# A change to a kernel

A Trainium2 kernel in raw Bass. Each change is traced through the code before it is run; then its result is given, and at the end why.

## The inputs

From the reference program:

~~~python
D_MODEL = 1024
BATCH = 1
SEQ = 1024
DEPTH = 1
DEC_BATCH = 8
DEC_SEQ = 16
PAST_LEN = 256
CHUNK = 64
EPS = 1e-6
NEG_INF = -1e30
N_HEADS_A = 8
N_KV_A = 2
GROUP_A = N_HEADS_A // N_KV_A
HEAD_DIM_A = 64
WINDOW = 128
WIN_CHUNKS = WINDOW // CHUNK
BAND = (WIN_CHUNKS + 1) * CHUNK
N_HEADS_B = 4
DK_B = 128
DV_B = 256
Q_A = N_HEADS_A * HEAD_DIM_A
KV_A = N_KV_A * HEAD_DIM_A
Q_B = N_HEADS_B * DK_B
V_B = N_HEADS_B * DV_B
D_IN = Q_A + 2 * KV_A + 2 * Q_B + 2 * V_B + 2 * D_MODEL
SPLITS = (Q_A,
          Q_A + KV_A,
          Q_A + 2 * KV_A,
          Q_A + 2 * KV_A + Q_B,
          Q_A + 2 * KV_A + 2 * Q_B,
          Q_A + 2 * KV_A + 2 * Q_B + V_B,
          Q_A + 2 * KV_A + 2 * Q_B + 2 * V_B)
N_KEYS = 128
N_EXPERTS = N_KEYS * N_KEYS
PEER_HEADS = 8
PEER_QDIM = 256
PEER_HALF = PEER_QDIM // 2
PEER_TOPK = 16
PEER_BLOCK = 128
kernel_name = 'streaming_swa_retention_peer_step'
_drawn_inputs = setup_inputs
def setup_inputs(seed: int = 0) -> dict:
    key = jax.random.key(seed)
    ks = jax.random.split(key, 20)
    f32 = jnp.float32
    def nrm(k, shape, scale):
        return jax.random.normal(k, shape, f32) * scale
    return {
        'x_prompt': nrm(ks[0], (BATCH, SEQ, D_MODEL), 1.0),
        'x_sample': nrm(ks[1], (DEC_BATCH, DEC_SEQ, D_MODEL), 1.0),
        'cache_swa_k': nrm(ks[2], (DEPTH, DEC_BATCH, WINDOW, N_KV_A, HEAD_DIM_A), 1.0),
        'cache_swa_v': nrm(ks[3], (DEPTH, DEC_BATCH, WINDOW, N_KV_A, HEAD_DIM_A), 1.0),
        'state_ret': nrm(ks[4], (DEPTH, DEC_BATCH, N_HEADS_B, DK_B, DV_B), 0.5),
        'norm_mix': 1.0 + nrm(ks[5], (DEPTH, D_MODEL), 0.01),
        'w_in': nrm(ks[6], (DEPTH, D_MODEL, D_IN), D_MODEL ** -0.5),
        'b_gate': nrm(ks[7], (DEPTH, 2 * D_MODEL), 0.02),
        'attn_sinks': nrm(ks[8], (DEPTH, N_HEADS_A), 0.5),
        'w_branch_a': nrm(ks[9], (DEPTH, Q_A, D_MODEL), Q_A ** -0.5),
        'w_branch_b': nrm(ks[10], (DEPTH, V_B, D_MODEL), V_B ** -0.5),
        'w_out': nrm(ks[11], (DEPTH, D_MODEL, D_MODEL), D_MODEL ** -0.5),
        'norm_ffn': 1.0 + nrm(ks[12], (DEPTH, D_MODEL), 0.01),
        'peer_w_q': nrm(ks[13], (DEPTH, D_MODEL, PEER_HEADS * PEER_QDIM), D_MODEL ** -0.5),
        'peer_sub_k1': nrm(ks[14], (DEPTH, N_KEYS, PEER_HALF), PEER_HALF ** -0.5),
        'peer_sub_k2': nrm(ks[15], (DEPTH, N_KEYS, PEER_HALF), PEER_HALF ** -0.5),
        'peer_u': nrm(ks[16], (DEPTH, N_EXPERTS, D_MODEL), D_MODEL ** -0.5),
        'peer_v': nrm(ks[17], (DEPTH, N_EXPERTS, D_MODEL), PEER_HEADS ** -0.5),
        'norm_final': 1.0 + nrm(ks[18], (D_MODEL,), 0.01),
    }
def setup_inputs(seed=0):
    import zlib
    import numpy as np
    out = dict(_drawn_inputs(seed))
    spreads = {}
    factors = {'norm_mix': 3.317,
     'b_gate': 5.9,
     'attn_sinks': 33.064,
     'norm_ffn': 12.088,
     'norm_final': 33.398}
    for name, (base, spread) in spreads.items():
        noise = np.random.default_rng([zlib.crc32(name.encode()), seed]).standard_normal(out[name].shape)
        drawn = base * np.exp(spread * noise) if base else spread * noise
        out[name] = jnp.asarray(drawn.astype(out[name].dtype))
    for name, factor in factors.items():
        out[name] = (out[name] * factor).astype(out[name].dtype)
    return out
~~~

## The kernel

This version passes the check below. Parts that the changes do not touch are left out, as marked.

~~~python
import math
from contextlib import ExitStack
import concourse.bass as bass
import numpy as np
from concourse import mybir
P = 128
D = 1024
KT = D // P
SEQ, DEC_B, DEC_S = 1024, 8, 16
NB = 1 + SEQ // P
CHUNK, WINDOW, EPS, NEG = 64, 128, 1e-6, -1e30
HA, KV, GRP, HD = 8, 2, 4, 64
# ... lines 13 to 16 left out
NKEY, PH, TOPK = 128, 8, 16
NEXP = NKEY * NKEY
NK = PH * TOPK
RING = 16
LOW = -3.0e38
LOG_DECAY = [math.log1p(-(2.0 ** (-5.0 - h))) for h in range(HB)]
f32 = mybir.dt.float32
u32 = mybir.dt.uint32
ALU = mybir.AluOpType
ACT = mybir.ActivationFunctionType
AX = mybir.AxisListType
def shape_tables():
# ... lines 29 to 34 left out
    row = np.arange(P)
# ... lines 36 to 47 left out
    t = {
        "ident": np.eye(P), "alibi": alibi, "alibi_s": alibi_s, "intra": intra, "intra_s": intra_s,
        "into": np.broadcast_to(into[None], (P, HB, P)), "into_s": np.broadcast_to(into_s[None], (P, HB, P)),
        "out_dec": out, "out_dec_s": out_s, "iota16": np.broadcast_to(np.arange(TOPK)[None, :], (P, TOPK)),
    }
    return {n: np.ascontiguousarray(a.reshape(P, -1).astype(np.float32)) for n, a in t.items()}
class Steps:
    def __init__(self, eng, sem, base=0):
        self.eng, self.sem, self.base, self.n = eng, sem, base, 0
    def did(self, ins):
        ins.then_inc(self.sem, 1)
        self.n += 1
    def settle(self):
# ... lines 61 to 66 stand in the diff
    with ctx:
        def sb(stack, name, shape, dt=f32):
            return stack.enter_context(nc.sbuf_tensor(name, shape, dt))
        def sem(name):
            return ctx.enter_context(nc.semaphore(name))
        def dram(name, shape, dt=f32):
            return nc.dram_tensor(name, shape, dt, kind="Internal").ap()
        z_d = dram("z_d", (NB * P, D_IN))
        x1_d = dram("x1_d", (NB * P, D))
        h2_d = dram("h2_d", (NB * P, D))
        idx_d = dram("idx_d", (NB * P, NK), u32)
        gate_d = dram("gate_d", (NB * P, NK))
        ps = ctx.enter_context(nc.psum_tensor("ps", [P, 8, 512], f32))
        ident = sb(ctx, "ident", [P, P])
        s_const = sem("s_const")
        def bank(b, n=1):
            return ps[:, b:b + n, :].rearrange("p b n -> p (b n)")
        def rows(ap, blk):
            return ap[bass.ds(blk * P, P), :] if not isinstance(blk, int) else ap[blk * P:(blk + 1) * P, :]
        s_xt, s_x, s_g = sem("s_xt"), sem("s_x"), sem("s_g")
        s_w = [sem(f"s_w{i}") for i in range(2)]
        s_ssq, s_ms, s_sq, s_rstd, s_xg = sem("s_ssq"), sem("s_ms"), sem("s_sq"), sem("s_rstd"), sem("s_xg")
        s_mm = sem("s_mm")
        s_zact, s_zdve = sem("s_zact"), sem("s_zdve")
        s_zst = [sem(f"s_zst{i}") for i in range(2)]
        s_zfree = [sem(f"s_zfree{i}") for i in range(2)]
        s_pool, s_sp = sem("s_pool"), sem("s_sp")
        AB = 6
        with ExitStack() as a:
# ... lines 96 to 100 left out
            ssq = sb(a, "ssq", [P, NB])
# ... lines 102 to 105 left out
            with nc.Block() as block:
                @block.sync
                def _(sp):
                    sp.dma_start(gm[:], t["norm_mix"]).then_inc(s_g, 16)
                    for k in range(KT):
                        sp.dma_start(xg[:, k, :], t["x_t"][k * P:(k + 1) * P, :]).then_inc(s_xt, 16)
                    sp.dma_start(xn[:], t["x"].rearrange("(b p) d -> p b d", p=P)).then_inc(s_x, 16)
                    sp.dma_start(ident[:], t["ident"]).then_inc(s_const, 16)
                    sp.sem_inc(s_zfree[0], 1)
                    sp.sem_inc(s_zfree[1], 1)
                    with sp.Fori(0, WT // 2) as i:
                        for p in range(2):
                            sp.wait_ge(s_zact, NB * i + (5 if p == 0 else 9) + AB // 2)
                            sp.sem_inc(s_sp, 1)
                            sp.wait_ge(s_zdve, NB * i + (4 if p == 0 else 9) + AB // 2)
                            sp.sem_inc(s_sp, 1)
                            sp.dma_start(z_t[:, :, bass.ds((2 * i + p) * WC, WC)], zo[:, p]).then_inc(s_zst[p], 16)
                            sp.wait_ge(s_zst[p], 16 * i + 16)
                            sp.sem_inc(s_zfree[p], 1)
                @block.gpsimd
                def _(g):
                    for p in range(2):
                        g.dma_start(w[:, p].rearrange("p k c -> p (k c)"), t["w_in"][p * P:(p + 1) * P, :]).then_inc(s_w[p], 16)
                    with g.Fori(1, WT // 2) as i:
                        for p in range(2):
                            g.wait_ge(s_mm, NB * (2 * i + p - 1))
                            g.sem_inc(s_pool, 1)
                            g.dma_start(w[:, p].rearrange("p k c -> p (k c)"),
                                        t["w_in"][bass.ds((2 * i + p) * P, P), :]).then_inc(s_w[p], 16)
                @block.scalar
                def _(act):
                    act.wait_ge(s_x, 16)
                    for b in range(NB):
                        if b >= 2:
                            act.wait_ge(s_ssq, b - 1)
                        S.activation(junk[:, b % 2, :], xn[:, b, :], ACT.Square, accum_out=ssq[:, b:b + 1]).then_inc(s_ssq, 1)
                    act.wait_ge(s_ms, 1)
                    S.activation(rstd[:], ssq[:], ACT.Sqrt).then_inc(s_sq, 1)
                    act.wait_ge(s_rstd, 1)
                    act.sem_inc(s_zact, AB // 2)
                    with act.Fori(0, WT // 2) as i:
                        for n in range(0, 2 * NB, 2):
                            if n in (0, 10):
                                act.wait_ge(s_zfree[n // NB], i + 1)
                            act.wait_ge(s_mm, 2 * NB * i + n + 1)
                            S.activation(zo[:, n // NB, n % NB, :], ps[:, n % AB, 0:WC], ACT.Copy,
                                         scale=rstd[:, n % NB:n % NB + 1]).then_inc(s_zact, 1)
                @block.vector
                def _(v):
                    v.wait_ge(s_g, 16)
                    for k in range(KT):
                        v.wait_ge(s_xt, 16 * KT)
# ... lines 158 to 172 left out
                def _(pe):
                    pe.wait_ge(s_xg, KT)
                    with pe.Fori(0, WT // 2) as i:
                        for n in range(2 * NB):
                            p, b = n // NB, n % NB
                            if b == 0:
                                pe.wait_ge(s_w[p], 16 * i + 16)
                            pe.wait_ge(s_zdve if n % 2 else s_zact, NB * i + n // 2 + 1)
                            for k in range(KT):
                                mm = T.matmul(ps[:, n % AB, 0:WC], xg[:, k, b * P:(b + 1) * P], w[:, p, k, :],
                                              start=(k == 0), stop=(k == KT - 1))
                            mm.then_inc(s_mm, 1)
# ... lines 185 to 191 left out
        s_vstep, s_qbd, s_tab = sem("b_dve_step"), sem("b_qbd"), sem("b_prompt_tables")
        with ExitStack() as b_:
            Z = sb(b_, "Z", [P, D_IN])
            X = sb(b_, "X", [P, D])
# ... lines 196 to 237 left out
            c_ = ExitStack()
# ... lines 239 to 354 left out
                V.tensor_tensor(X[:], X[:], bank(6, 2), ALU.add).then_inc(s["x1"], 1)
# ... lines 356 to 361 left out
            with nc.Block() as block:
                @block.sync
                def _(sp):
# ... lines 365 to 413 left out
                def _(pe):
# ... lines 415 to 492 left out
                def _(act):
# ... lines 494 to 496 left out
                    S.activation(kbT[:].rearrange("p h n -> p (h n)"), bank(2), ACT.Copy).then_inc(s["qkv"], 1)
                    act_exps(act, 0, WINDOW + DEC_S)
                    act.wait_ge(s["pt"], 1)
                    S.activation(PT[:, :, 0, :], bank(0, 2).rearrange("p (b n) -> p b n", b=DEC_B), ACT.Copy).then_inc(s["ptc"], 1)
                    act_tail(act, 0)
                    with act.Fori(1, NB) as blk:
                        act.wait_ge(s["t1"], blk + 1)
                        S.activation(qaT[:].rearrange("p h n -> p (h n)"), bank(0), ACT.Copy)
                        S.activation(kbT[:].rearrange("p h n -> p (h n)"), bank(2), ACT.Copy).then_inc(s["qkv"], 1)
                        act_exps(act, blk, 2 * P)
                        act.wait_ge(s["pt"], blk + 1)
                        S.activation(PT[:, 0:4].rearrange("p h c n -> p (h c n)"), bank(0, 2), ACT.Copy).then_inc(s["ptc"], 1)
                        act_tail(act, blk)
                @block.vector
                def _(v):
# ... lines 512 to 520 left out
                    V.tensor_copy(qbT[:].rearrange("p h n -> p (h n)"), bank(1)).then_inc(s_qbd, 1)
# ... lines 522 to 524 left out
                    V.tensor_tensor(diag, bank(1).rearrange("p (h b n) -> p h b n", h=HB, b=DEC_B),
                                    into_s[:].rearrange("p h (b n) -> p h b n", b=DEC_B), ALU.mult).then_inc(s_qm, 1)
# ... lines 527 to 540 left out
                    V.tensor_copy(PT[0:DEC_S, :, 1, :], ps[0:DEC_S, 2:4, :].rearrange("p c (b n) -> p (c b) n", n=P)).then_inc(s["ptc"], 1)
                    v.wait_ge(s["oat"], 1)
                    V.tensor_copy(oaT[:].rearrange("p j n -> p (j n)"), bank(4)).then_inc(s["oatc"], 1)
                    v.wait_ge(s["st"], 1)
                    V.tensor_tensor(atm[:].rearrange("p h n -> p (h n)"), bank(5), intra_s[:].rearrange("p h n -> p (h n)"), ALU.mult).then_inc(s["atm"], 1)
                    v.wait_ge(s["ro"], 1)
                    for h in range(HB):
                        v.wait_ge(s_smm, h + 1)
                        V.scalar_tensor_tensor(st_s[:, h].rearrange("p b n -> p (b n)"), st_s[:, h].rearrange("p b n -> p (b n)"),
                                               math.exp(DEC_S * LOG_DECAY[h]), bank(0, 4), ALU.mult, ALU.add).then_inc(s_supd, 1)
# ... lines 551 to 556 left out
                    with v.Fori(1, NB) as blk:
                        step = Steps(v, s_vstep, 1 + (blk - 1) * DVE_B)
# ... lines 559 to 566 left out
                        V.tensor_copy(qbT[:].rearrange("p h n -> p (h n)"), bank(1))
                        V.tensor_copy(kaT[:, 1], ps[:, 3, 0:P]).then_inc(s["qkv"], 1)
                        v.wait_ge(s["scores"], blk + 1)
                        sc = ps[:, 4:8, :].rearrange("p b (h n) -> p (b h) n", h=2)
                        V.scalar_tensor_tensor(Pr[:, :, P:], sc[:, :, P:], HD ** -0.5, alibi[:, :, P:], ALU.mult, ALU.add)
                        V.scalar_tensor_tensor(Pr[:, :, 0:P], sc[:, :, 0:P], HD ** -0.5, alibi_c[:], ALU.mult, ALU.add).then_inc(s["sm_s"], 1)
                        dve_softmax(v, blk, 2 * P, sink[:], step)
                        dve_probs(v, blk, 2 * P)
                        v.wait_ge(s["pt"], blk + 1)
                        V.tensor_copy(PT[:, 4:8].rearrange("p h c n -> p (h c n)"), bank(2, 2)).then_inc(s["ptc"], 1)
                        v.wait_ge(s["st"], blk + 1)
                        V.tensor_tensor(atm[:].rearrange("p h n -> p (h n)"), bank(5), intra[:].rearrange("p h n -> p (h n)"), ALU.mult).then_inc(s["atm"], 1)
                        v.wait_ge(s["oat"], blk + 1)
                        V.tensor_copy(oaT[:].rearrange("p j n -> p (j n)"), bank(4)).then_inc(s["oatc"], 1)
                        V.tensor_copy(kaT[:, 0], kaT[:, 1])
                        V.tensor_copy(va[:, 0], va[:, 1])
                        V.tensor_copy(alibi_c[:], alibi[:, :, 0:P]).then_inc(s["keep"], 1)
                        v.wait_ge(s["kvp"], blk)
                        for h in range(HB):
                            q = V.scalar_tensor_tensor(st[:, h, :], st[:, h, :], math.exp(P * LOG_DECAY[h]),
                                                       ps[:, 2 + h // 2, (h % 2) * DV:(h % 2 + 1) * DV], ALU.mult, ALU.add)
# ... lines 588 to 596 stand in the diff
            io = sb(c_, "io", [P, TOPK])
            H = sb(c_, "H", [P, D])
            hT = sb(c_, "hT", [P, KT, P])
            Q = sb(c_, "Q", [P, 16, P])
            qT = sb(c_, "qT", [P, 16, P])
            SC = sb(c_, "SC", [P, 16, NKEY])
            VV = sb(c_, "VV", [P, 16, TOPK])
            II = sb(c_, "II", [P, 16, TOPK], u32)
            IF = sb(c_, "IF", [P, 16, TOPK])
            CA = sb(c_, "CA", [P, PH, TOPK * TOPK])
            BV = sb(c_, "BV", [P, PH, TOPK])
            BP = sb(c_, "BP", [P, PH, TOPK], u32)
            AU = sb(c_, "AU", [P, 2, NK], u32)
            AF = sb(c_, "AF", [P, 2, NK])
            I12 = sb(c_, "I12", [P, 2, NK])
# ... lines 612 to 860 stand in the diff
    i = {n: np.asarray(a) for n, a in inputs.items()}
    x = np.concatenate([i["x_sample"].reshape(P, D), i["x_prompt"].reshape(SEQ, D)], 0)
    pair = [h for j in range(GRP) for h in (j, GRP + j)]
    w_in = i["w_in"][0]
    w_in = np.concatenate([w_in[:, :HA * HD].reshape(D, HA, HD)[:, pair].reshape(D, HA * HD), w_in[:, HA * HD:]], 1)
    sinks = i["attn_sinks"][0]
    a = {
        "x": x, "x_t": x.T,
        "w_in": w_in.reshape(KT, P, WT, WC).transpose(2, 1, 0, 3).reshape(WT * P, KT * WC),
        "norm_mix": i["norm_mix"][0].reshape(KT, P).T,
        "b_gate": i["b_gate"], "norm_ffn": i["norm_ffn"], "norm_final": i["norm_final"].reshape(1, D),
        "sinks": sinks.reshape(1, HA), "sinks_rows": np.repeat(sinks, DEC_S).reshape(P, 1),
        "cache_kt": i["cache_swa_k"].reshape(DEC_B * WINDOW, P).T,
# ... lines 874 to 877 left out
        "peer_w_q": i["peer_w_q"][0], "sub_k1t": i["peer_sub_k1"][0].T, "sub_k2t": i["peer_sub_k2"][0].T,
        "peer_u": i["peer_u"][0], "peer_v": i["peer_v"][0],
# ... lines 880 to 895 left out
~~~

## The check

Each version is built for the chip and then run in the instruction-level simulator with its race detector on. The run must end, and the outputs must be finite and agree with the reference within bounds. A version can fail by a data race, a semaphore race, a deadlock, NaN or inf, wrong values, a read of memory that it has not written, or a refusal by the build. The simulator fills memory that was never written with NaN and refuses most reads of bytes that still belong to an earlier tile. The race detector takes semaphore waits and drains, with what follows from them, as order. Queue order serves between TensorE's matmuls and transposes, except in the row-tile case below; on another engine it does not order a compute instruction's write after an earlier compute instruction's read, whatever the distance. It also counts as data races, when nothing orders them, two engines on one PSUM bank and 32-partition quadrant, reads included; two matmuls from different row tiles of one tiling mode into one bank and quadrant; and two Pool instructions in which different Q7 cores both read or both write the same 16 partitions, the cores being counted from each operand's start partition. A wait on an engine's compute instruction covers its earlier compute instructions. Most reads of SBUF or PSUM bytes last written under another tensor's name are refused, padding included.

## Change 1, to the kernel above

~~~diff
--- before.py
+++ after.py
@@ -61,6 +61,7 @@
         self.eng.wait_ge(self.sem, self.base + self.n)
 DVE_B = 2
 DVE_C = 15
+STEPS_C = 1 + (NB - 1) * DVE_B
 def trunk_kernel(nc, t, o):
     V, S, G, T = nc.vector, nc.scalar, nc.gpsimd, nc.tensor
     ctx = ExitStack()
@@ -588,9 +589,13 @@
                         q.then_inc(s["stn"], 1)
                         dve_tail(v, blk, step)
                         assert step.n == DVE_B, step.n
-        names = "hld ht htc q qc qt qtc sc scc v1 cand b2 ab abf i1 idxf idx gd ge gs gr gate gst".split()
-        c = {n: sem("c_" + n) for n in names}
-        s_cw, s_cgate = sem("c_weights"), sem("c_gate_steps")
+        c = {n: sem("c_" + n) for n in "hld ht hcp htc q qc qt qtc sc scc v1 cand b2 ab abf idxf idx gd ge gsum gr gate".split()}
+        d = {n: sem("d_" + n) for n in "x1 nf freed gelu act wgt accz y ssq ms sq r yo yst ixl ixd pool gtc".split()}
+        s_cw, s_cgate = sem("c_weights"), sem("c_carry")
+        s_ring = [sem(f"d_ring{i}") for i in range(RING)]
+        UG = NK // PH
+        ORDER = [("u", 0)] + [x for g in range(1, PH) for x in (("u", g), ("v", g - 1))] + [("v", PH - 1)]
+        USES = 2 * NK // RING
         with ExitStack() as c_:
             wq = sb(c_, "wq", [P, KT, PH * 256])
             kt = sb(c_, "kt", [P, 2, NKEY])
@@ -612,249 +617,279 @@
             IX = sb(c_, "IX", [P, NK], u32)
             GT = sb(c_, "GT", [P, PH, TOPK])
             GS = sb(c_, "GS", [P, PH])
+            ring = sb(c_, "ring", [P, RING, D])
+            X1 = sb(c_, "X1", [P, D])
+            H2 = sb(c_, "H2", [P, D])
+            IXD = sb(c_, "IXD", [P, NK], u32)
+            GD = sb(c_, "GD", [P, NK])
+            DOT = sb(c_, "DOT", [P, NK])
+            GE = sb(c_, "GE", [P, NK])
+            WG = sb(c_, "WG", [P, NK])
+            ACC = sb(c_, "ACC", [P, 2, D])
+            nf = sb(c_, "nf", [P, D])
+            m4 = sb(c_, "m4", [P, 4])
+            def pe_keys(pe, blk):
+                pe.wait_ge(c["hld"], 16 * blk + 16)
+                pe.wait_ge(c["v1"], blk + 1)
+                for k in range(KT):
+                    mm = T.transpose(ps[:, k // 4, (k % 4) * P:(k % 4 + 1) * P], H[:, k * P:(k + 1) * P], ident[:])
+                mm.then_inc(c["ht"], 1)
+                pe.wait_ge(c["htc"], blk + 1)
+                for n in range(4):
+                    for k in range(KT):
+                        mm = T.matmul(bank(4 + n), hT[:, k, :], wq[:, k, n * 512:(n + 1) * 512], start=(k == 0), stop=(k == KT - 1))
+                    mm.then_inc(c["q"], 1)
+                pe.wait_ge(c["qc"], 2 * blk + 2)
+                for n in range(16):
+                    mm = T.transpose(ps[:, n // 4, (n % 4) * P:(n % 4 + 1) * P], Q[:, n, :], ident[:])
+                mm.then_inc(c["qt"], 1)
+                pe.wait_ge(c["qtc"], 2 * blk + 2)
+                for n in range(16):
+                    mm = T.matmul(ps[:, 4 + n // 4, (n % 4) * P:(n % 4 + 1) * P], qT[:, n, :], kt[:, n % 2, :], start=True, stop=True)
+                mm.then_inc(c["sc"], 1)
+            def act_keys_first(act, blk):
+                act.wait_ge(c["ht"], blk + 1)
+                S.activation(hT[:].rearrange("p k n -> p (k n)"), bank(0, 2), ACT.Copy).then_inc(c["htc"], 1)
+                act.wait_ge(c["q"], 4 * blk + 2)
+                S.activation(Q[:, 0:8].rearrange("p k n -> p (k n)"), bank(4, 2), ACT.Copy).then_inc(c["qc"], 1)
+            def act_keys_second(act, blk):
+                act.wait_ge(c["q"], 4 * blk + 4)
+                S.activation(Q[:, 8:16].rearrange("p k n -> p (k n)"), bank(6, 2), ACT.Copy).then_inc(c["qc"], 1)
+                act.wait_ge(c["qt"], blk + 1)
+                for i in range(2):
+                    S.activation(qT[:, 8 * i:8 * i + 8].rearrange("p k n -> p (k n)"), bank(2 * i, 2), ACT.Copy).then_inc(c["qtc"], 1)
+                act.wait_ge(c["sc"], blk + 1)
+                act.wait_ge(c["scc"], blk + 1)
+                S.activation(SC[:].rearrange("p k n -> p (k n)"), bank(4, 4), ACT.Copy).then_inc(c["v1"], 1)
+            def act_gates(act, blk):
+                act.wait_ge(c["gd"], blk + 1)
+                S.activation(GT[:], GT[:], ACT.Exp).then_inc(c["ge"], 1)
+            def act_gelu(act, blk, grp):
+                act.wait_ge(d["act"], PH * blk + grp + 1)
+                cols = slice(grp * UG, (grp + 1) * UG)
+                S.activation(GE[:, cols], DOT[:, cols], ACT.Gelu_apprx_tanh).then_inc(d["gelu"], 1)
+            def act_norm(act, blk):
+                act.wait_ge(d["y"], blk + 1)
+                S.activation(ACC[:, 1], ACC[:, 0], ACT.Square, accum_out=m4[:, 0:1]).then_inc(d["ssq"], 1)
+                act.wait_ge(d["ms"], blk + 1)
+                S.activation(m4[:, 2:3], m4[:, 1:2], ACT.Sqrt).then_inc(d["sq"], 1)
+            def pool_gathers(g, blk):
+                g.wait_ge(d["ixd"], blk + 1)
+                g.sem_inc(d["pool"], 1)
+                for n in range(2 * NK):
+                    kind, grp = ORDER[n // UG]
+                    if n % 4 == 0:
+                        g.wait_ge(d["freed"], 2 * NK * blk + n + 4)
+                        g.sem_inc(d["pool"], 1)
+                    if (kind, n % UG) == ("u", 0) and grp == PH - 1:
+                        g.wait_ge(d["ixl"], blk + 1)
+                        g.sem_inc(d["pool"], 1)
+                    k = grp * UG + n % UG
+                    gather = g.indirect_dma_start(ring[:, n % RING, :], None, t["peer_u"] if kind == "u" else t["peer_v"],
+                                                  bass.IndirectOffsetOnAxis(ap=IXD[:, k:k + 1], axis=0))
+                    gather.then_inc(s_ring[n % RING], 16)
+            def carry(v):
+                v.sem_inc(s_cgate, 1)
+            def dve_maxima(vals, src, lo, n, step):
+                for i in range(n):
+                    q = V.max(vals[:, i, lo:lo + 8], src[:, i, :])
+                step.did(q)
+            def dve_places(pos, vals, src, lo, n):
+                for i in range(n):
+                    q = V.max_index(pos[:, i, lo:lo + 8], vals[:, i, lo:lo + 8], src[:, i, :])
+                return q
+            def dve_replace(vals, src, n, step):
+                for i in range(n):
+                    q = V.match_replace(src[:, i, :], vals[:, i, 0:8], src[:, i, :], LOW)
+                step.did(q)
+            PARTS = 20
+            def dve_keys(part, v, blk, step):
+                if part == 0:
+                    v.wait_ge(c["v1"], blk + 2)
+                elif part in (6, 11):
+                    v.wait_ge(c["cand"] if part == 6 else c["b2"], blk + 1)
+                elif part == 5:
+                    v.wait_ge(c["scc"], blk + 2)
+                elif part == 12:
+                    v.wait_ge(c["abf"], blk + 1)
+                elif part != 19:
+                    step.settle()
+                if part < 11:
+                    carry(v)
+                oh = CA[:].rearrange("p h (k i) -> p (h k) i", i=TOPK)
+                oh4 = CA[:].rearrange("p h (k i) -> p h k i", i=TOPK)
+                if part in (0, 3):
+                    dve_maxima(VV, SC, 0 if part == 0 else 8, 16, step)
+                elif part == 1:
+                    step.did(dve_places(II, VV, SC, 0, 16))
+                elif part == 2:
+                    dve_replace(VV, SC, 16, step)
+                elif part == 4:
+                    dve_places(II, VV, SC, 8, 16).then_inc(c["scc"], 1)
+                elif part == 5:
+                    step.did(V.tensor_copy(IF[:], II[:]))
+                    V.tensor_tensor(CA[:].rearrange("p h (i j) -> p h i j", i=TOPK),
+                                    VV[:, 0::2, :].unsqueeze(3).to_broadcast([P, PH, TOPK, TOPK]),
+                                    VV[:, 1::2, :].unsqueeze(2).to_broadcast([P, PH, TOPK, TOPK]), ALU.add).then_inc(c["cand"], 1)
+                elif part in (6, 9):
+                    dve_maxima(BV, CA, 0 if part == 6 else 8, PH, step)
+                elif part == 7:
+                    step.did(dve_places(BP, BV, CA, 0, PH))
+                elif part == 8:
+                    dve_replace(BV, CA, PH, step)
+                elif part == 10:
+                    dve_places(BP, BV, CA, 8, PH).then_inc(c["b2"], 1)
+                elif part == 11:
+                    v.wait_ge(d["gtc"], blk + 1)
+                    V.tensor_tensor(GT[:], BV[:], BV[:, :, 0:1].to_broadcast([P, PH, TOPK]), ALU.subtract).then_inc(c["gd"], 1)
+                    bp = BP[:].rearrange("p h k -> p (h k)")
+                    V.tensor_scalar(AU[:, 0], bp, 4, None, ALU.logical_shift_right)
+                    V.tensor_scalar(AU[:, 1], bp, 15, None, ALU.bitwise_and).then_inc(c["ab"], 1)
+                    v.wait_ge(c["ab"], blk + 1)
+                    V.tensor_copy(AF[:], AU[:]).then_inc(c["abf"], 1)
+                elif part in (12, 15):
+                    step.did(V.tensor_tensor(oh, AF[:, (part - 12) // 3, :].unsqueeze(2).to_broadcast([P, NK, TOPK]),
+                                             io[:].unsqueeze(1).to_broadcast([P, NK, TOPK]), ALU.is_equal))
+                elif part in (13, 16):
+                    step.did(V.tensor_tensor(oh4, oh4, IF[:, (part - 13) // 3::2, :].unsqueeze(2).to_broadcast([P, PH, TOPK, TOPK]), ALU.mult))
+                elif part in (14, 17):
+                    step.did(V.tensor_reduce(I12[:, (part - 14) // 3, :], oh, op=ALU.add, axis=AX.X))
+                elif part == 18:
+                    V.scalar_tensor_tensor(I12[:, 0, :], I12[:, 0, :], float(NKEY), I12[:, 1, :], ALU.mult, ALU.add).then_inc(c["idxf"], 1)
+                    v.wait_ge(c["idxf"], blk + 1)
+                    V.tensor_copy(IX[:], I12[:, 0, :]).then_inc(c["idx"], 1)
+                elif part == 19:
+                    v.wait_ge(c["ge"], blk + 1)
+                    V.tensor_reduce(GS[:], GT[:], op=ALU.add, axis=AX.X).then_inc(c["gsum"], 1)
+                    v.wait_ge(c["gsum"], blk + 1)
+                    V.reciprocal(GS[:], GS[:]).then_inc(c["gr"], 1)
+                    v.wait_ge(c["gr"], blk + 1)
+                    V.tensor_tensor(GT[:], GT[:], GS[:].unsqueeze(2).to_broadcast([P, PH, TOPK]), ALU.mult).then_inc(c["gate"], 1)
+            def dve_hand_over(v, blk):
+                v.wait_ge(c["hld"], 16 * blk + 16)
+                V.tensor_copy(H2[:], H[:]).then_inc(c["hcp"], 1)
+                v.wait_ge(c["gate"], blk + 1)
+                V.tensor_copy(GD[:], GT[:].rearrange("p h k -> p (h k)")).then_inc(d["gtc"], 1)
+            def dve_hand_over_places(v, blk):
+                v.wait_ge(c["idx"], blk + 1)
+                V.tensor_copy(IXD[:, 0:NK - UG], IX[:, 0:NK - UG]).then_inc(d["ixd"], 1)
+            def dve_hand_over_last_places(v):
+                V.tensor_copy(IXD[:, NK - UG:], IX[:, NK - UG:]).then_inc(d["ixl"], 1)
+            FIRST_PART = 7
+            def dve_experts(v, blk, more):
+                if more:
+                    step = Steps(v, s_vstep, STEPS_C + DVE_C * (blk + 1))
+                v.wait_ge(c["hcp"], blk + 1)
+                v.wait_ge(d["gtc"], blk + 2)
+                for n in range(2 * NK):
+                    kind, grp = ORDER[n // UG]
+                    k = grp * UG + n % UG
+                    if more and n % (UG // 2) == 0:
+                        part = n // (UG // 2) - FIRST_PART
+                        if 0 <= part < PARTS:
+                            dve_keys(part, v, blk + 1, step)
+                    if kind == "v" and n % UG == 0:
+                        cols = slice(grp * UG, (grp + 1) * UG)
+                        v.wait_ge(d["gelu"], PH * blk + grp + 1)
+                        V.tensor_tensor(WG[:, cols], GE[:, cols], GD[:, cols], ALU.mult).then_inc(d["wgt"], 1)
+                        v.wait_ge(d["wgt"], PH * blk + grp + 1)
+                        if more and grp == PH - 1:
+                            dve_hand_over(v, blk + 1)
+                    if more and n == 2 * NK - UG // 2:
+                        dve_hand_over_places(v, blk + 1)
+                    row = ring[:, n % RING, :]
+                    v.wait_ge(s_ring[n % RING], USES * 16 * blk + 16 * (n // RING + 1))
+                    if kind == "u":
+                        V.tensor_tensor_reduce(out=row, in0=row, in1=H2[:], scale=1.0, scalar=0.0, op0=ALU.mult,
+                                               op1=ALU.add, accum_out=DOT[:, k:k + 1]).then_inc(d["freed"], 1)
+                        if n % UG == UG - 1:
+                            v.wait_ge(d["freed"], 2 * NK * blk + RING + n + 1)
+                            v.sem_inc(d["act"], 1)
+                    elif k < 2:
+                        V.tensor_scalar(ACC[:, k], row, WG[:, k:k + 1], None, ALU.mult).then_inc(d["freed"], 1)
+                    else:
+                        v.wait_ge(d["freed"], 2 * NK * blk + RING + n - 1)
+                        V.scalar_tensor_tensor(ACC[:, k % 2], row, WG[:, k:k + 1], ACC[:, k % 2], ALU.mult, ALU.add).then_inc(d["freed"], 1)
+                if more:
+                    dve_hand_over_last_places(v)
+                v.wait_ge(d["freed"], 2 * NK * blk + RING + 2 * NK)
+                V.tensor_tensor(ACC[:, 0], ACC[:, 0], ACC[:, 1], ALU.add).then_inc(d["accz"], 1)
+                v.wait_ge(d["accz"], blk + 1)
+                v.wait_ge(d["x1"], 16 * blk + 16)
+                V.tensor_tensor(ACC[:, 0], ACC[:, 0], X1[:], ALU.add).then_inc(d["y"], 1)
+                v.wait_ge(d["ssq"], blk + 1)
+                V.tensor_scalar(m4[:, 1:2], m4[:, 0:1], 1.0 / D, EPS, ALU.mult, ALU.add).then_inc(d["ms"], 1)
+                v.wait_ge(d["sq"], blk + 1)
+                V.reciprocal(m4[:, 3:4], m4[:, 2:3]).then_inc(d["r"], 1)
+                v.wait_ge(d["r"], blk + 1)
+                V.scalar_tensor_tensor(X1[:], ACC[:, 0], m4[:, 3:4], nf[:], ALU.mult, ALU.mult).then_inc(d["yo"], 1)
             with nc.Block() as block:
                 @block.sync
                 def _(sp):
+                    sp.dma_start(H[:], rows(h2_d, 0)).then_inc(c["hld"], 16)
                     for k in range(KT):
                         sp.dma_start(wq[:, k], t["peer_w_q"][k * P:(k + 1) * P, :]).then_inc(s_cw, 16)
                     sp.dma_start(kt[:, 0], t["sub_k1t"]).then_inc(s_cw, 16)
                     sp.dma_start(kt[:, 1], t["sub_k2t"]).then_inc(s_cw, 16)
                     sp.dma_start(io[:], t["iota16"]).then_inc(s_cw, 16)
-                    sp.dma_start(H[:], rows(h2_d, 0)).then_inc(c["hld"], 16)
+                    sp.dma_start(nf[:], t["norm_final"].to_broadcast([P, D])).then_inc(d["nf"], 16)
+                    sp.dma_start(X1[:], rows(x1_d, 0)).then_inc(d["x1"], 16)
                     with sp.Fori(1, NB) as blk:
                         sp.wait_ge(c["ht"], blk)
+                        sp.wait_ge(c["hcp"], blk)
                         sp.dma_start(H[:], rows(h2_d, blk)).then_inc(c["hld"], 16)
-                        sp.wait_ge(c["gate"], blk)
-                        sp.wait_ge(c["idx"], blk)
-                        sp.dma_start(rows(idx_d, blk - 1), IX[:]).then_inc(c["gst"], 16)
-                        sp.dma_start(rows(gate_d, blk - 1), GT[:].rearrange("p h k -> p (h k)")).then_inc(c["gst"], 16)
-                    sp.wait_ge(c["gate"], NB)
-                    sp.wait_ge(c["idx"], NB)
-                    sp.dma_start(rows(idx_d, NB - 1), IX[:]).then_inc(c["gst"], 16)
-                    sp.dma_start(rows(gate_d, NB - 1), GT[:].rearrange("p h k -> p (h k)")).then_inc(c["gst"], 16)
-                    sp.wait_ge(c["gst"], 32 * NB)
+                        sp.wait_ge(d["yo"], blk)
+                        sp.dma_start(rows(o["y"], blk - 1), X1[:]).then_inc(d["yst"], 16)
+                        sp.wait_ge(d["yst"], 16 * blk)
+                        sp.dma_start(X1[:], rows(x1_d, blk)).then_inc(d["x1"], 16)
+                    sp.wait_ge(d["yo"], NB)
+                    sp.dma_start(rows(o["y"], NB - 1), X1[:]).then_inc(d["yst"], 16)
+                    sp.wait_ge(d["yst"], 16 * NB)
                 @block.tensor
                 def _(pe):
                     pe.wait_ge(s_cw, 16 * (KT + 3))
                     with pe.Fori(0, NB) as blk:
-                        pe.wait_ge(c["hld"], 16 * blk + 16)
-                        for k in range(KT):
-                            mm = T.transpose(ps[:, k // 4, (k % 4) * P:(k % 4 + 1) * P], H[:, k * P:(k + 1) * P], ident[:])
-                        mm.then_inc(c["ht"], 1)
-                        pe.wait_ge(c["htc"], blk + 1)
-                        pe.wait_ge(c["v1"], blk + 1)
-                        for n in range(4):
-                            for k in range(KT):
-                                mm = T.matmul(bank(4 + n), hT[:, k, :], wq[:, k, n * 512:(n + 1) * 512], start=(k == 0), stop=(k == KT - 1))
-                            mm.then_inc(c["q"], 1)
-                        pe.wait_ge(c["qc"], 2 * blk + 2)
-                        for n in range(16):
-                            mm = T.transpose(ps[:, n // 4, (n % 4) * P:(n % 4 + 1) * P], Q[:, n, :], ident[:])
-                        mm.then_inc(c["qt"], 1)
-                        pe.wait_ge(c["qtc"], 2 * blk + 2)
-                        for n in range(16):
-                            mm = T.matmul(ps[:, 4 + n // 4, (n % 4) * P:(n % 4 + 1) * P], qT[:, n, :], kt[:, n % 2, :], start=True, stop=True)
-                        mm.then_inc(c["sc"], 1)
+                        pe_keys(pe, blk)
                 @block.scalar
                 def _(act):
                     act.sem_inc(c["v1"], 1)
-                    with act.Fori(0, NB) as blk:
-                        act.wait_ge(c["ht"], blk + 1)
-                        S.activation(hT[:].rearrange("p k n -> p (k n)"), bank(0, 2), ACT.Copy).then_inc(c["htc"], 1)
-                        act.wait_ge(c["q"], 4 * blk + 2)
-                        S.activation(Q[:, 0:8].rearrange("p k n -> p (k n)"), bank(4, 2), ACT.Copy).then_inc(c["qc"], 1)
-                        act.wait_ge(c["q"], 4 * blk + 4)
-                        S.activation(Q[:, 8:16].rearrange("p k n -> p (k n)"), bank(6, 2), ACT.Copy).then_inc(c["qc"], 1)
-                        act.wait_ge(c["qt"], blk + 1)
-                        for i in range(2):
-                            S.activation(qT[:, 8 * i:8 * i + 8].rearrange("p k n -> p (k n)"), bank(2 * i, 2), ACT.Copy).then_inc(c["qtc"], 1)
-                        act.wait_ge(c["sc"], blk + 1)
-                        act.wait_ge(c["scc"], blk + 1)
-                        S.activation(SC[:].rearrange("p k n -> p (k n)"), bank(4, 4), ACT.Copy).then_inc(c["v1"], 1)
-                        act.wait_ge(c["gd"], blk + 1)
-                        S.activation(GT[:], GT[:], ACT.Exp).then_inc(c["ge"], 1)
+                    act_keys_first(act, 0)
+                    act_keys_second(act, 0)
+                    act_gates(act, 0)
+                    with act.Fori(0, NB - 1) as blk:
+                        act_keys_first(act, blk + 1)
+                        act_gelu(act, blk, 0)
+                        act_keys_second(act, blk + 1)
+                        for grp in range(1, 5):
+                            act_gelu(act, blk, grp)
+                        act_gates(act, blk + 1)
+                        for grp in range(5, PH):
+                            act_gelu(act, blk, grp)
+                        act_norm(act, blk)
+                    for grp in range(PH):
+                        act_gelu(act, NB - 1, grp)
+                    act_norm(act, NB - 1)
                 @block.vector
                 def _(v):
                     v.sem_inc(c["scc"], 1)
-                    def top16(width, n, src, vals, pos, step):
-                        for i in range(n):
-                            q = V.max(vals[:, i, 0:8], src[:, i, :])
-                        step.did(q)
-                        step.settle()
-                        v.sem_inc(s_cgate, 1)
-                        for i in range(n):
-                            q = V.max_index(pos[:, i, 0:8], vals[:, i, 0:8], src[:, i, :])
-                        step.did(q)
-                        step.settle()
-                        v.sem_inc(s_cgate, 1)
-                        for i in range(n):
-                            q = V.match_replace(src[:, i, :], vals[:, i, 0:8], src[:, i, :], LOW)
-                        step.did(q)
-                        step.settle()
-                        v.sem_inc(s_cgate, 1)
-                        for i in range(n):
-                            q = V.max(vals[:, i, 8:16], src[:, i, :])
-                        step.did(q)
-                        step.settle()
-                        v.sem_inc(s_cgate, 1)
-                        for i in range(n):
-                            q = V.max_index(pos[:, i, 8:16], vals[:, i, 8:16], src[:, i, :])
-                        return q
-                    with v.Fori(0, NB) as blk:
-                        step = Steps(v, s_vstep, 1 + (NB - 1) * DVE_B + blk * DVE_C)
-                        v.wait_ge(c["v1"], blk + 2)
-                        v.sem_inc(s_cgate, 1)
-                        q = top16(NKEY, 16, SC, VV, II, step)
-                        q.then_inc(c["scc"], 1)
-                        v.wait_ge(c["scc"], blk + 2)
-                        step.did(V.tensor_copy(IF[:], II[:]))
-                        V.tensor_tensor(CA[:].rearrange("p h (i j) -> p h i j", i=TOPK),
-                                        VV[:, 0::2, :].unsqueeze(3).to_broadcast([P, PH, TOPK, TOPK]),
-                                        VV[:, 1::2, :].unsqueeze(2).to_broadcast([P, PH, TOPK, TOPK]), ALU.add).then_inc(c["cand"], 1)
-                        v.wait_ge(c["cand"], blk + 1)
-                        v.sem_inc(s_cgate, 1)
-                        q = top16(TOPK * TOPK, PH, CA, BV, BP, step)
-                        q.then_inc(c["b2"], 1)
-                        v.wait_ge(c["b2"], blk + 1)
-                        bp = BP[:].rearrange("p h k -> p (h k)")
-                        V.tensor_scalar(AU[:, 0], bp, 4, None, ALU.logical_shift_right)
-                        V.tensor_scalar(AU[:, 1], bp, 15, None, ALU.bitwise_and).then_inc(c["ab"], 1)
-                        v.wait_ge(c["ab"], blk + 1)
-                        V.tensor_copy(AF[:], AU[:]).then_inc(c["abf"], 1)
-                        v.wait_ge(c["abf"], blk + 1)
-                        for f in range(2):
-                            oh = CA[:].rearrange("p h (k i) -> p (h k) i", i=TOPK)
-                            step.did(V.tensor_tensor(oh, AF[:, f, :].unsqueeze(2).to_broadcast([P, NK, TOPK]),
-                                                     io[:].unsqueeze(1).to_broadcast([P, NK, TOPK]), ALU.is_equal))
-                            step.settle()
-                            oh4 = CA[:].rearrange("p h (k i) -> p h k i", i=TOPK)
-                            step.did(V.tensor_tensor(oh4, oh4, IF[:, f::2, :].unsqueeze(2).to_broadcast([P, PH, TOPK, TOPK]), ALU.mult))
-                            step.settle()
-                            step.did(V.tensor_reduce(I12[:, f, :], oh, op=ALU.add, axis=AX.X))
-                            step.settle()
-                        V.scalar_tensor_tensor(I12[:, 0, :], I12[:, 0, :], float(NKEY), I12[:, 1, :], ALU.mult, ALU.add).then_inc(c["idxf"], 1)
-                        v.wait_ge(c["idxf"], blk + 1)
-                        v.wait_ge(c["gs"], blk + 1)
-                        V.tensor_copy(IX[:], I12[:, 0, :]).then_inc(c["idx"], 1)
-                        V.tensor_tensor(GT[:], BV[:], BV[:, :, 0:1].to_broadcast([P, PH, TOPK]), ALU.subtract).then_inc(c["gd"], 1)
-                        v.wait_ge(c["ge"], blk + 1)
-                        V.tensor_reduce(GS[:], GT[:], op=ALU.add, axis=AX.X).then_inc(c["i1"], 1)
-                        v.wait_ge(c["i1"], blk + 1)
-                        V.reciprocal(GS[:], GS[:]).then_inc(c["gr"], 1)
-                        v.wait_ge(c["gr"], blk + 1)
-                        V.tensor_tensor(GT[:], GT[:], GS[:].unsqueeze(2).to_broadcast([P, PH, TOPK]), ALU.mult).then_inc(c["gate"], 1)
-                        assert step.n == DVE_C, step.n
-                @block.gpsimd
-                def _(g):
-                    g.sem_inc(c["gs"], 1)
-                    with g.Fori(1, NB) as blk:
-                        g.wait_ge(c["gst"], 32 * blk)
-                        g.sem_inc(c["gs"], 1)
-        s_ring = [sem(f"d_ring{i}") for i in range(RING)]
-        d = {n: sem("d_" + n) for n in "ld freed gelu act wgt accz y ssq ms sq r yo yst pool steps".split()}
-        UG = 16
-        order = [("u", g) for g in range(1)]
-        for g in range(1, NK // UG):
-            order += [("u", g), ("v", g - 1)]
-        order += [("v", NK // UG - 1)]
-        with ExitStack() as d_:
-            ring = sb(d_, "ring", [P, RING, D])
-            X1 = sb(d_, "X1", [P, D])
-            H2 = sb(d_, "H2", [P, D])
-            IXD = sb(d_, "IXD", [P, NK], u32)
-            GD = sb(d_, "GD", [P, NK])
-            DOT = sb(d_, "DOT", [P, NK])
-            GE = sb(d_, "GE", [P, NK])
-            WG = sb(d_, "WG", [P, NK])
-            ACC = sb(d_, "ACC", [P, 2, D])
-            nf = sb(d_, "nf", [P, D])
-            sq = sb(d_, "sq", [P, D])
-            m4 = sb(d_, "m4", [P, 4])
-            with nc.Block() as block:
-                @block.sync
-                def _(sp):
-                    sp.dma_start(nf[:], t["norm_final"].to_broadcast([P, D])).then_inc(d["pool"], 16)
-                    def load(blk):
-                        sp.dma_start(IXD[:], rows(idx_d, blk)).then_inc(d["ld"], 16)
-                        sp.dma_start(H2[:], rows(h2_d, blk)).then_inc(d["ld"], 16)
-                        sp.dma_start(GD[:], rows(gate_d, blk)).then_inc(d["ld"], 16)
-                    load(0)
-                    sp.dma_start(X1[:], rows(x1_d, 0)).then_inc(d["ld"], 16)
-                    with sp.Fori(1, NB) as blk:
-                        sp.wait_ge(d["yo"], blk)
-                        sp.dma_start(rows(o["y"], blk - 1), ACC[:, 0]).then_inc(d["yst"], 16)
-                        load(blk)
-                        sp.wait_ge(d["yst"], 16 * blk)
-                        sp.dma_start(X1[:], rows(x1_d, blk)).then_inc(d["ld"], 16)
-                    sp.wait_ge(d["yo"], NB)
-                    sp.dma_start(rows(o["y"], NB - 1), ACC[:, 0]).then_inc(d["yst"], 16)
-                    sp.wait_ge(d["yst"], 16 * NB)
+                    v.sem_inc(d["gtc"], 1)
+                    v.sem_inc(d["freed"], RING)
+                    v.wait_ge(s_cw, 16 * (KT + 3))
+                    v.wait_ge(d["nf"], 16)
+                    step = Steps(v, s_vstep, STEPS_C)
+                    for part in range(PARTS):
+                        dve_keys(part, v, 0, step)
+                    assert step.n == DVE_C, step.n
+                    dve_hand_over(v, 0)
+                    dve_hand_over_places(v, 0)
+                    dve_hand_over_last_places(v)
+                    with v.Fori(0, NB - 1) as blk:
+                        dve_experts(v, blk, True)
+                    dve_experts(v, NB - 1, False)
                 @block.gpsimd
                 def _(g):
                     with g.Fori(0, NB) as blk:
-                        g.wait_ge(d["ld"], 64 * blk + 64)
-                        g.sem_inc(d["steps"], 1)
-                        n = 0
-                        for kind, grp in order:
-                            for k in range(grp * UG, grp * UG + UG):
-                                if n % 4 == 0:
-                                    g.wait_ge(d["freed"], 2 * NK * blk + n + 4)
-                                    g.sem_inc(d["steps"], 1)
-                                g.indirect_dma_start(ring[:, n % RING, :], None, t["peer_u"] if kind == "u" else t["peer_v"],
-                                                     bass.IndirectOffsetOnAxis(ap=IXD[:, k:k + 1], axis=0)).then_inc(s_ring[n % RING], 16)
-                                n += 1
-                @block.scalar
-                def _(act):
-                    with act.Fori(0, NB) as blk:
-                        for grp in range(NK // UG):
-                            act.wait_ge(d["act"], (NK // UG) * blk + grp + 1)
-                            S.activation(GE[:, grp * UG:(grp + 1) * UG], DOT[:, grp * UG:(grp + 1) * UG], ACT.Gelu_apprx_tanh).then_inc(d["gelu"], 1)
-                        act.wait_ge(d["y"], blk + 1)
-                        S.activation(sq[:], ACC[:, 0], ACT.Square, accum_out=m4[:, 0:1]).then_inc(d["ssq"], 1)
-                        act.wait_ge(d["ms"], blk + 1)
-                        S.activation(m4[:, 2:3], m4[:, 1:2], ACT.Sqrt).then_inc(d["sq"], 1)
-                @block.vector
-                def _(v):
-                    v.sem_inc(d["freed"], RING)
-                    v.wait_ge(d["pool"], 16)
-                    with v.Fori(0, NB) as blk:
-                        v.wait_ge(d["ld"], 64 * blk + 64)
-                        n = 0
-                        for kind, grp in order:
-                            if kind == "v":
-                                v.wait_ge(d["gelu"], (NK // UG) * blk + grp + 1)
-                                V.tensor_tensor(WG[:, grp * UG:(grp + 1) * UG], GE[:, grp * UG:(grp + 1) * UG],
-                                                GD[:, grp * UG:(grp + 1) * UG], ALU.mult).then_inc(d["wgt"], 1)
-                                v.wait_ge(d["wgt"], (NK // UG) * blk + grp + 1)
-                            for k in range(grp * UG, grp * UG + UG):
-                                row = ring[:, n % RING, :]
-                                v.wait_ge(s_ring[n % RING], (2 * NK // RING) * 16 * blk + 16 * (n // RING + 1))
-                                if kind == "u":
-                                    q = V.tensor_tensor_reduce(out=row, in0=row, in1=H2[:], scale=1.0, scalar=0.0,
-                                                               op0=ALU.mult, op1=ALU.add, accum_out=DOT[:, k:k + 1])
-                                    q.then_inc(d["freed"], 1)
-                                    if k % UG == UG - 1:
-                                        v.wait_ge(d["freed"], 2 * NK * blk + RING + n + 1)
-                                        v.sem_inc(d["act"], 1)
-                                else:
-                                    acc = ACC[:, k % 2]
-                                    if k < 2:
-                                        q = V.tensor_scalar(acc, row, WG[:, k:k + 1], None, ALU.mult)
-                                    else:
-                                        v.wait_ge(d["freed"], 2 * NK * blk + RING + n - 1)
-                                        q = V.scalar_tensor_tensor(acc, row, WG[:, k:k + 1], acc, ALU.mult, ALU.add)
-                                    q.then_inc(d["freed"], 1)
-                                n += 1
-                        v.wait_ge(d["freed"], 2 * NK * blk + RING + 2 * NK)
-                        V.tensor_tensor(ACC[:, 0], ACC[:, 0], ACC[:, 1], ALU.add).then_inc(d["accz"], 1)
-                        v.wait_ge(d["accz"], blk + 1)
-                        V.tensor_tensor(ACC[:, 0], ACC[:, 0], X1[:], ALU.add).then_inc(d["y"], 1)
-                        v.wait_ge(d["ssq"], blk + 1)
-                        V.tensor_scalar(m4[:, 1:2], m4[:, 0:1], 1.0 / D, EPS, ALU.mult, ALU.add).then_inc(d["ms"], 1)
-                        v.wait_ge(d["sq"], blk + 1)
-                        V.reciprocal(m4[:, 3:4], m4[:, 2:3]).then_inc(d["r"], 1)
-                        v.wait_ge(d["r"], blk + 1)
-                        V.scalar_tensor_tensor(ACC[:, 0], ACC[:, 0], m4[:, 3:4], nf[:], ALU.mult, ALU.mult).then_inc(d["yo"], 1)
+                        pool_gathers(g, blk)
 def kernel(**inputs):
     import concourse.bacc as bacc
     from concourse.bass_utils import run_bass_kernel_spmd
~~~

### Trace

1. The diff in order.
   - `STEPS_C` = 1 + 8·2 = 17, the base of `s_vstep` for the last phase.
   - The `c` and `d` semaphores are now made side by side; `hcp`, `gsum`, `gtc`, `ixd`, `ixl`, `x1` and `nf` are new.
   - The `d_` buffers (`ring`, `X1`, `H2`, `IXD`, `GD`, `DOT`, `GE`, `WG`, `ACC`, `nf`, `m4`) join the `c_` stack, and `sq` is gone.
   - PE and ACT bodies become helpers. `pe_keys` waits on `v1` before its first transpose.
   - `act_norm` squares into `ACC[:, 1]`.
   - `pool_gathers` waits on `ixd` and `ixl` instead of on loads.
   - Vector key work is cut into 20 parts run inside `dve_experts`. `dve_hand_over*` copy H, GT and IX into H2, GD and IXD.
   - The output goes through `X1`. The `idx_d` and `gate_d` round trips vanish, with the `gst` and `gs` waits.

2. Space per partition. The key buffers are wq 64 KiB, kt 1, H and hT 8, Q, qT and SC 24, VV, II and IF 3, CA 8, BV and BP 1, AU, AF and I12 3, IX and GT 1, io and GS about 0.1. That is 113.1 KiB. The expert buffers are ring 64, X1 and H2 8, IXD, GD, DOT, GE and WG 2.5, ACC 8, nf 4: 86.5 KiB. With `ident` the total is about 200.1 KiB, under the ≈208 KiB the Trainium skill gives in "SBUF — State Buffer". The margin is over 5 KiB. Semaphores in this phase are 22 + 18 + 18, which grows nothing much.

3. Do the step counts match? `did` runs in parts 0, 1, 2, 3 (4), 5 (5), 6 to 9 (9), and 12 to 17 (15). That equals `DVE_C` = 15. Block 0 uses base 17, block 1 base 32, block 8 base 17 + 120. Part 4 ends on `scc` and part 10 on `b2`; part 5 waits `scc`, part 11 waits `b2`. Consistent.

4. Where do the parts fall? `part = n // 8 - 7`: part 0 at n=56, part 11 at 144, part 18 at 200, part 19 at 208. ORDER puts u(g) at index 2g-1, v(g) at 2g+2 and v7 at 15, so the H/GT hand-over is at n=240 and the IXD one at n=248. Both follow every part.

5. Can Vector and ACT block each other? For blk=0 ACT does `act_keys_first(1)`, gelu 0, `act_keys_second(1)`, gelu 1 to 4, gates(1), gelu 5 to 7, norm. Part 0 of block 1 at n=56 needs `v1` ≥ 3. ACT needs `act` ≥ 1, given at n=15, and `scc` ≥ 2, given by block 0. Gates needs gelu 4 (u4 ends at n=127) and `gd` (n=144). Vector needs gelu 5 at n=192 and u5 ends at n=159. Part 19 then finds `ge`. No cycle.

6. Does SP close a cycle? Its trip 1 loads H(1) after `ht` and `hcp` ≥ 1, both from block 0, then waits `yo` ≥ 1, stores X1, waits `yst` and loads X1(1). Trip 2 needs `ht` ≥ 2 (PE keys 1) and `hcp` ≥ 2 (n=240 of block 0), already past. H(2) arrives during experts 1, before ACT can reach gelu 0 of that block, and needs nothing from experts 1. The last trip, 8, loads H(8) and X1(8); the epilogue stores block 8 at `yo` ≥ 9.

7. Pool against Vector. For block 1, n=0, Pool wants `freed` ≥ 260. The initial 16 plus 244 consumed rows meets this after n=243, and `ixd` ≥ 2 comes at n=248. Vector needs nothing from block 1 gathers by then. `ixl` ≥ 2 is needed only at n=208 of block 1 and comes at the end of block 0. Slot reuse: `freed` ≥ n+4 means rows up to n-13 are done, exactly the batch n..n+3.

8. Is IXD overwritten while a gather still reads it? At n=248 columns 0..111 are written. The last gathers with k < 112 are v6, n=224..239, whose `s_ring` waits Vector has passed. Group 7 uses 112..127, written after the wait for n=255. Block 1 gathers with k ≥ 112 begin only past the `ixl` wait. The ring semaphore has one gather in flight per slot, because a slot's refill needs `freed`, so the Trainium skill's warning in "DMA: Bandwidth & Descriptors" about two DMAs on one semaphore does not bite.

9. Is IX rewritten at part 18 before the last-places copy has read it? That copy has no wait on `ixl` in Vector, but in `dve_experts` `accz` is incremented by a later Vector instruction and waited at once, which covers it; the copy before the loop is covered by the `freed` wait at n=15. I12's reader is closed by the `idx` wait.

10. H2 and GD. The H2 copy at n=240 follows u7's `freed` wait at n=223, so all reads are done. GD's last reader is closed by the `wgt` wait just before. The next block waits `hcp` ≥ blk+1 and `gtc` ≥ blk+2; for blk=0, `hcp` is 1 and `gtc` is 1+1. Block 8 wants 9 and 10, which are reached. GT is rewritten at part 11 only after `gtc` ≥ b+1. H is reloaded after both `ht` and `hcp`.

11. Scratch reuse across blocks. CA is written in part 5 after part 18 settled the reduce. VV's reader is closed by `cand`, II's by the same later instruction, IF's by part 17, BV's and BP's by `ab`, AU's by `abf`, AF's by part 16, GS's by `gate`. DOT and GE are guarded by `gelu` and by `act`, whose increment follows the `wgt` wait.

12. Does the square into `ACC[:, 1]` collide? Its Vector reader is closed by `accz` before `y`, and Vector waits `ssq` before the next block writes it. `ACC[:, 0]` is last read by the `yo` instruction with no wait on `yo` in Vector; the next write is at n=32, after the `freed` wait at n=15, whose instruction is later. Closed.

13. X1: read at `y`, written after the `ssq`, `sq` and `r` waits, stored after `yo`, reloaded after `yst`, awaited through `x1` at 16·blk+16. The phase b stores of x1_d are left out; the printed lines do not show their waits.

14. PSUM: `pe_keys` waits `v1` ≥ b+1 before touching banks 0 and 1, covering ACT's reads of 0..3 and 4..7 for block b-1. `qc` and `qtc` guard the rest. ACT's Q read of banks 4 and 5 while PE fills 6 and 7 touches different banks.

15. Initial increments: `scc`, `gtc`, `freed` come from Vector and `v1` from ACT, each the same engine that increments later, so no mixed producers. Arithmetic and operand layouts are those of the old code. New copies are same-dtype SBUF copies; IX is u32 to u32.

16. Nothing found fails. The riskiest new access is the partial IXD overwrite during group 7's gathers, closed by `v.wait_ge(s_ring[n % RING], ...)` and the column split. The forecast is that the version passes; the remaining doubt sits in unprinted lines.

Verdict before the run: it passes the check (chance of passing: 86 in 100).

### Result

The version passed the check.

## Why change 1 passed

A near version failed with a data race:

~~~text
RaceCondition: Single-core race (core 0)
WRITE(IXD) without proper synchronization with prior op READ(IXD) that updates d_ring8 to 256, but this WRITE only waited on d_ring8 >= 240.
Prior Instruction I-4617 :  PL DMACopy out=[dt.float32@ring_set+8192:[[16384, 128], [1, 1024]]] in=[dt.float32@in_peer_v_set:[[1024, 16384], [1, 1024]], dt.uint32@IXD_set+120:[[128, 128], [1, 1]], R[Pool_last_index_4615]] queue=qPoolDynamic mode=Copy oob_is_err=True cce_op=AluOpType.bypass single_packet=False ant_dge_precooked=False  update:S[d_ring8]+=16
[cut]
~~~

From that version to this one:

~~~diff
--- before.py
+++ after.py
@@ -591,5 +591,5 @@
                         assert step.n == DVE_B, step.n
         c = {n: sem("c_" + n) for n in "hld ht hcp htc q qc qt qtc sc scc v1 cand b2 ab abf idxf idx gd ge gsum gr gate".split()}
-        d = {n: sem("d_" + n) for n in "x1 nf freed gelu act wgt accz y ssq ms sq r yo yst issued ixd pool gtc".split()}
+        d = {n: sem("d_" + n) for n in "x1 nf freed gelu act wgt accz y ssq ms sq r yo yst ixl ixd pool gtc".split()}
         s_cw, s_cgate = sem("c_weights"), sem("c_carry")
         s_ring = [sem(f"d_ring{i}") for i in range(RING)]
@@ -682,8 +682,10 @@
                         g.wait_ge(d["freed"], 2 * NK * blk + n + 4)
                         g.sem_inc(d["pool"], 1)
+                    if (kind, n % UG) == ("u", 0) and grp == PH - 1:
+                        g.wait_ge(d["ixl"], blk + 1)
+                        g.sem_inc(d["pool"], 1)
                     k = grp * UG + n % UG
                     gather = g.indirect_dma_start(ring[:, n % RING, :], None, t["peer_u"] if kind == "u" else t["peer_v"],
-                                                  bass.IndirectOffsetOnAxis(ap=IXD[:, k:k + 1], axis=0),
-                                                  engine_sem=d["issued"] if n == 2 * NK - 1 else None)
+                                                  bass.IndirectOffsetOnAxis(ap=IXD[:, k:k + 1], axis=0))
                     gather.then_inc(s_ring[n % RING], 16)
             def carry(v):
@@ -771,5 +773,7 @@
             def dve_hand_over_places(v, blk):
                 v.wait_ge(c["idx"], blk + 1)
-                V.tensor_copy(IXD[:], IX[:]).then_inc(d["ixd"], 1)
+                V.tensor_copy(IXD[:, 0:NK - UG], IX[:, 0:NK - UG]).then_inc(d["ixd"], 1)
+            def dve_hand_over_last_places(v):
+                V.tensor_copy(IXD[:, NK - UG:], IX[:, NK - UG:]).then_inc(d["ixl"], 1)
             FIRST_PART = 7
             def dve_experts(v, blk, more):
@@ -793,5 +797,4 @@
                             dve_hand_over(v, blk + 1)
                     if more and n == 2 * NK - UG // 2:
-                        v.wait_ge(d["issued"], blk + 1)
                         dve_hand_over_places(v, blk + 1)
                     row = ring[:, n % RING, :]
@@ -808,4 +811,6 @@
                         v.wait_ge(d["freed"], 2 * NK * blk + RING + n - 1)
                         V.scalar_tensor_tensor(ACC[:, k % 2], row, WG[:, k:k + 1], ACC[:, k % 2], ALU.mult, ALU.add).then_inc(d["freed"], 1)
+                if more:
+                    dve_hand_over_last_places(v)
                 v.wait_ge(d["freed"], 2 * NK * blk + RING + 2 * NK)
                 V.tensor_tensor(ACC[:, 0], ACC[:, 0], ACC[:, 1], ALU.add).then_inc(d["accz"], 1)
@@ -878,4 +883,5 @@
                     dve_hand_over(v, 0)
                     dve_hand_over_places(v, 0)
+                    dve_hand_over_last_places(v)
                     with v.Fori(0, NB - 1) as blk:
                         dve_experts(v, blk, True)
~~~

The place most easily broken is the reload of the offsets in `IXD` while the block's last gathers may still read them. At n=248 Vector has waited `s_ring` only through n=247; gathers 240 to 255 are `("v", 7)` and read columns 112 to 127. The passing version writes `IXD[:, 0:NK - UG]` there, columns 0 to 111, whose last readers (n=224 to 239) are already waited for. Columns 112 to 127 are copied by `dve_hand_over_last_places(v)` after the wait for n=255. Pool waits `d["ixl"]` before gather n=208, the first to use those columns.

The near version copied all of `IXD` at n=248 behind `d["issued"]`. Its message names the reader: I-4617, offset column 120, which is 112 + 8, so n=248 in slot 8. That gather raises `d_ring8` to 256, while the last wait on that slot (n=232) was for 240. The rule comes from the message: the checker accepts the gather's completion semaphore as the end of its offset read, and did not accept `issued`. The Trainium skill's "DMA: Bandwidth & Descriptors" likewise gives the completion semaphore as the ordering a kernel author has. Whether `issued` would suffice on the chip was not run.

The trace in hindsight. The forecast was right. Step 8 decided it: it placed v6 at n=224 to 239, group 7's value rows at 240 to 255, and matched the column split to the waits already passed, the same pair the near version's message names. Step 7 closed the Pool side with `ixd` and `ixl`, and step 9 the source `IX`. Step 13 left the stores of `x1_d` open because those lines are not printed; the pass settles that doubt for the simulator only.

To carry over. When a change refills an offset table in place while indirect DMAs still use it, list the columns that the outstanding gathers read and check that each rewritten column's last gather has had its completion semaphore awaited; in the near version a wait on an issue-side semaphore was not accepted.
